# A change to a kernel

A Trainium2 kernel in raw Bass. Each change is traced through the code before it is run; then its result is given, and at the end why.

## The inputs

From the reference program:

~~~python
D_MODEL = 2048
BATCH = 1
SEQ = 256
DEPTH = 1
RMS_EPS = 1e-6
ATTN_HEADS = 16
ATTN_HEAD_DIM = 128
Q_LORA = 512
KV_LORA = 256
IDX_HEADS = 16
IDX_DIM = 64
INDEX_TOPK = 256
Q_BLOCK = 128
SSM_EXPAND = 2
SSM_INNER = SSM_EXPAND * D_MODEL
SSM_HEAD_DIM = 64
SSM_HEADS = SSM_INNER // SSM_HEAD_DIM
SSM_GROUPS = 8
SSM_HEADS_PER_GROUP = SSM_HEADS // SSM_GROUPS
SSM_STATE = 128
SSM_CONV = 4
SSM_CONV_DIM = SSM_INNER + 2 * SSM_GROUPS * SSM_STATE
SSM_CHUNK = 256
PEER_HEADS = 8
PEER_NKEYS = 128
PEER_EXPERTS = PEER_NKEYS * PEER_NKEYS
PEER_KEY_DIM = 128
PEER_TOPK = 16
PEER_BLOCK = 128
IN_WIDTHS = (Q_LORA, KV_LORA, IDX_DIM, IDX_HEADS, SSM_INNER, SSM_CONV_DIM, SSM_HEADS, D_MODEL, D_MODEL)
IN_WIDTH = sum(IN_WIDTHS)
IN_OFFSETS = tuple(int(o) for o in np.cumsum(IN_WIDTHS)[:-1])
kernel_name = "hybrid_dsa_mamba2_peer_block"
_drawn_inputs = setup_inputs
def setup_inputs(seed: int = 0) -> dict:
    key = jax.random.key(seed)
    ks = jax.random.split(key, 26)
    L = DEPTH
    f32 = jnp.float32
    def nrm(k, shape, fan_in):
        return jax.random.normal(k, shape, f32) * (fan_in ** -0.5)
    def gain(k, n):
        return 1.0 + 0.02 * jax.random.normal(k, (L, n), f32)
    dt0 = jnp.exp(jax.random.uniform(ks[13], (L, SSM_HEADS), f32, minval=float(np.log(1e-3)), maxval=float(np.log(1e-1))))
    return {
        "x": jax.random.normal(ks[0], (BATCH, SEQ, D_MODEL), f32),
        "g_norm1": gain(ks[1], D_MODEL),
        "w_in": nrm(ks[2], (L, D_MODEL, IN_WIDTH), D_MODEL),
        "g_cq": gain(ks[3], Q_LORA),
        "g_ckv": gain(ks[4], KV_LORA),
        "w_uq": nrm(ks[5], (L, Q_LORA, ATTN_HEADS * ATTN_HEAD_DIM), Q_LORA),
        "w_ukv": nrm(ks[6], (L, KV_LORA, ATTN_HEADS * 2 * ATTN_HEAD_DIM), KV_LORA),
        "g_qn": gain(ks[7], ATTN_HEAD_DIM),
        "g_kn": gain(ks[8], ATTN_HEAD_DIM),
        "w_iq": nrm(ks[9], (L, Q_LORA, IDX_HEADS * IDX_DIM), Q_LORA),
        "w_o_attn": nrm(ks[10], (L, ATTN_HEADS * ATTN_HEAD_DIM, D_MODEL), ATTN_HEADS * ATTN_HEAD_DIM),
        "conv_w": nrm(ks[11], (L, SSM_CONV, SSM_CONV_DIM), SSM_CONV),
        "conv_b": 0.02 * jax.random.normal(ks[12], (L, SSM_CONV_DIM), f32),
        "dt_bias": dt0 + jnp.log(-jnp.expm1(-dt0)),
        "a_log": jnp.log(jax.random.uniform(ks[14], (L, SSM_HEADS), f32, minval=1.0, maxval=16.0)),
        "d_skip": 1.0 + 0.1 * jax.random.normal(ks[15], (L, SSM_HEADS), f32),
        "g_ssm": gain(ks[16], SSM_INNER),
        "w_o_ssm": nrm(ks[17], (L, SSM_INNER, D_MODEL), SSM_INNER),
        "w_out": nrm(ks[18], (L, D_MODEL, D_MODEL), D_MODEL),
        "g_norm2": gain(ks[19], D_MODEL),
        "w_peer_q": nrm(ks[20], (L, D_MODEL, PEER_HEADS * 2 * PEER_KEY_DIM), D_MODEL),
        "peer_keys": nrm(ks[21], (L, PEER_HEADS, 2, PEER_NKEYS, PEER_KEY_DIM), PEER_KEY_DIM),
        "peer_u": nrm(ks[22], (L, PEER_EXPERTS, D_MODEL), D_MODEL),
        "peer_v": nrm(ks[23], (L, PEER_EXPERTS, D_MODEL), PEER_HEADS),
    }
def setup_inputs(seed=0):
    import zlib
    import numpy as np
    out = dict(_drawn_inputs(seed))
    spreads = {}
    factors = {'g_cq': 3.142,
     'g_ckv': 5.605,
     'g_qn': 6.281,
     'g_kn': 7.519,
     'g_ssm': 16.726,
     'conv_b': 3.958,
     'g_norm2': 7.468}
    for name, (base, spread) in spreads.items():
        noise = np.random.default_rng([zlib.crc32(name.encode()), seed]).standard_normal(out[name].shape)
        drawn = base * np.exp(spread * noise) if base else spread * noise
        out[name] = __import__('jax').numpy.asarray(drawn.astype(out[name].dtype))
    for name, factor in factors.items():
        out[name] = (out[name] * factor).astype(out[name].dtype)
    return out
~~~

## The kernel

This version passes the check below. Parts that the changes do not touch are left out, as marked.

~~~python
from contextlib import ExitStack
import concourse.bass as bass
from concourse import mybir
ALU = mybir.AluOpType
ACT = mybir.ActivationFunctionType
AX = mybir.AxisListType
# ... lines 7 to 12 stand in the diff
PIECE_KC = 2
RING = 4
AHEAD = RING - 1
# ... lines 16 to 21 stand in the diff
EPS = 1e-6
RSQRT_MAGIC = float(0x5F3759DF)
class Steps:
    def __init__(self, eng, sem):
        self.eng, self.sem, self.n, self.offset = eng, sem, 0, 0
    def mark(self, instruction):
        instruction.then_inc(self.sem, 1)
        self.n += 1
        return self.n
    def wait(self, n=None):
        self.eng.wait_ge(self.sem, self.offset + (self.n if n is None else n))
    def wait_apart(self, passed):
        self.wait()
        self.eng.sem_inc(passed, 1)
    def enter(self, index, per_trip, first=0):
        self.n -= first * per_trip
        self.start, self.per = self.n, per_trip
        self.offset, self.first = index * per_trip, first
# ... lines 40 to 42 left out
def hybrid_block(nc, x, g_norm1, w_in, g_cq, g_ckv, w_uq, w_ukv, g_qn, g_kn, w_iq, w_o_attn,
                 conv_w, conv_b, dt_bias, a_log, d_skip, g_ssm, w_o_ssm, w_out,
                 g_norm2, w_peer_q, peer_keys, peer_u, peer_v, out):
    T, D = x.shape[1], x.shape[2]
    NT = T // P
    KC = D // P
# ... lines 49 to 54 left out
    SH = dt_bias.shape[1]
    INNER = g_ssm.shape[1]
    SG = 8
    GH = SH // SG
    SHD = INNER // SH
# ... lines 60 to 63 left out
    PH = peer_keys.shape[1]
    NK = peer_keys.shape[3]
    PK = 16
# ... lines 67 to 76 left out
    KP = KC // PIECE_KC
# ... lines 78 to 88 left out
    G_P = 4 * KP
    n_wout = n_ssm + SG * G_P
    n_pq = n_wout + 4 * KP
    n_all = n_pq + 4 * KP
# ... lines 93 to 96 left out
    top = [(nc.sbuf_base + 63) // 64 * 64]
    most = [0]
    def sb(name, shape, dtype=F32):
        size = 4
        for s in shape[1:]:
            size *= s
        t = nc.alloc_sbuf_tensor_at(name, shape, dtype, offset=top[0])
        top[0] += (size + 31) // 32 * 32
        most[0] = max(most[0], top[0])
        return t
# ... lines 107 to 125 left out
    r_act = top[0]
    act_hi = sb("act_hi", [P, KC, T], F32R)
    act_lo = sb("act_lo", [P, KC, T], F32R)
    w_raw = sb("w_raw", [P, RING, PIECE_KC, BANK])
    w_hi = sb("w_hi", [P, RING, PIECE_KC, BANK], F32R)
    w_lo = sb("w_lo", [P, RING, PIECE_KC, BANK], F32R)
    conv_g = sb("conv_g", [P, TAPS + 1, 4])
    r_bc = top[0]
    bc_t = sb("bc_t", [P, 2 * SG, T])
    r_after_bc = top[0]
    attn_hi = sb("attn_hi", [P, HEADS, T], F32R)
    attn_lo = sb("attn_lo", [P, HEADS, T], F32R)
    r_after_attn = top[0]
# ... lines 139 to 160 left out
    top[0] = r_qi
# ... lines 162 to 164 left out
    top[0] = r_attn_end
# ... lines 166 to 168 left out
    top[0] = r_after_bc
    x_sb = sb("x_sb", [P, NT, D])
    x_junk = sb("x_junk", [P, D])
    rows = sb("rows", [P, 3, P])
    cqn = sb("cqn", [P, NT, QL])
    assert top[0] <= r_after_attn
    top[0] = r_attn_end
    ckvn = sb("ckvn", [P, NT, KVL])
    kidx2 = sb("kidx2", [P, NT, 2, IDXD])
    sp = sb("sp", [P, 8, NT * SH])
    x_junk2 = sb("x_junk2", [P, D])
    qi_lo = sb("qi_lo", [P, IDXH * IDXD // P, T], F32R)
    top[0] = r_after_bc
# ... lines 182 to 184 left out
    r_after_y = top[0]
# ... lines 186 to 202 left out
    UNITS = NT * PH
    top[0] = r_after_y
    x1 = sb("x1", [P, NT, D])
    r_keys = top[0]
    keys = sb("keys", [P, 2 * PH, P])
    top[0] = r_keys
    h2 = sb("h2", [P, NT, D])
    keys_t = sb("keys_t", [P, 2 * PH, NK])
    r_late = top[0]
    top[0] = r_bc
# ... lines 213 to 216 left out
    top[0] = r_after_bc
# ... lines 218 to 229 left out
    g_max = sb("g_max", [P, UNITS])
    g_sum = sb("g_sum", [P, UNITS])
    g_inv = sb("g_inv", [P, UNITS])
    eid = sb("eid", [P, UNITS, PK], U32)
    gate = sb("gate", [P, UNITS, PK])
    dots = sb("dots", [P, 2, PK])
# ... lines 236 to 243 stand in the diff
    top[0] = r_ident_end
    cand = sb("cand", [P, 2, PK, PK])
    pick = sb("pick", [P, 2, PK, PK])
    assert top[0] <= r_consts
    top[0] = r_act
    u_slots = sb("u_slots", [P, U_RING, D])
    r_v = top[0]
    v_slots = sb("v_slots", [P, V_RING, D])
    assert r_v == r_act + 2 * KC * T * 4 and 2 * D * 4 == RING * PIECE_KC * BANK * 4
    assert U_RING * D * 4 <= 2 * KC * T * 4
    assert top[0] <= r_after_bc and most[0] <= nc.sbuf_usable_end, most[0]
    with ExitStack() as ctx:
        def sem(name):
            return ctx.enter_context(nc.semaphore(name))
        acc = [ctx.enter_context(nc.psum_tensor(f"acc{i}", [P, 2, BANK], F32)) for i in "AB"]
        A, B = acc
        small = ctx.enter_context(nc.psum_tensor("small", [P, 2, BANK], F32))
        pair_d = ctx.enter_context(nc.psum_tensor("pair_d", [P, 2, BANK], F32))
        raw_landed = [sem(f"raw_landed{i}") for i in range(RING)]
        hi_split = sem("hi_split")
        lo_split = sem("lo_split")
        w_used = sem("w_used")
        acc_free_act = sem("acc_free_act")
        acc_free_dve = sem("acc_free_dve")
        small_full = sem("small_full")
        small_free_act = sem("small_free_act")
# ... lines 270 to 278 left out
        pool_passed = sem("pool_passed")
# ... lines 280 to 322 left out
        h2_ready = sem("h2_ready")
        unit_ids = sem("unit_ids")
        top_ready = sem("top_ready")
        gate_exp = sem("gate_exp")
        u_landed = [sem(f"u_landed{i}") for i in range(U_RING)]
        v_landed = [sem(f"v_landed{i}") for i in range(V_RING)]
        u_free = sem("u_free")
# ... lines 330 to 332 left out
        gelued = sem("gelued")
        weighed = sem("weighed")
        scaled = sem("scaled")
# ... lines 336 to 341 stand in the diff
        U_idx = U_first + 4
        U_cum = U_idx + IDXH
        U_attn = U_cum + 1
# ... lines 345 to 348 left out
        G_U, G_ACT, G_DVE = 4, 2, 2
        sf_act_g, sf_dve_g = sf_act_j + J * J_ACT, sf_dve_j + J * J_DVE
        U_late = U_ssm + SG * G_U
        sf_act_l, sf_dve_l = sf_act_g + SG * G_ACT, sf_dve_g + SG * G_DVE
# ... lines 353 to 358 left out
        af_dve_l, af_act_l = af_dve_g + 5 * SG, af_act_g + 2 * SG
# ... lines 360 to 368 left out
        def top_units(u):
            return range(2 * u, 2 * u + 2) if u < 8 else range(0)
# ... lines 371 to 377 left out
        def v_freed(r):
            return v_groups(r if r < V_IN_U else r + U_RING)
        def v_slot(n):
            if V_IN_U <= n < V_IN_U + U_RING:
                return u_slots[:, n - V_IN_U, :]
            return v_slots[:, v_ring(n) % V_RING, :]
        def v_landing(n):
# ... lines 385 to 390 stand in the diff
                    + sum(m % RING == k % RING and m <= k for m in gates))
        class At:
            def __init__(self, k, index=0, per=0):
# ... lines 394 to 396 left out
            def count(self, add=0):
# ... lines 398 to 411 left out
        def done(eng, at):
            eng.wait_ge(w_used, at.count(1))
        block = ctx.enter_context(nc.Block())
        @block.sync
        def _(sp):
            for t in range(NT):
                sp.dma_start(x_sb[:, t, :], x[0, t * P:(t + 1) * P, :]).then_inc(x_landed[t], 16)
            def piece(n, local, w, row0, col0, width=BANK):
                slot = local % RING
                if not (isinstance(n, int) and n < RING):
                    sp.wait_ge(lo_split, n - RING + 1)
                src = w[0, bass.ds(row0, PIECE_KC * P), bass.ds(col0, width)]
                sp.dma_start(w_raw[:, slot, :, 0:width],
                             src.rearrange("(k p) n -> p k n", p=P)).then_inc(raw_landed[slot], 16)
            def full_block(n, local, w, col0, width=BANK):
                for j in range(KP):
                    piece(n + j, local + j, w, j * PIECE_KC * P, col0, width)
            def gate_block(n, local, g):
                for j in range(KP):
                    slot = (local + j) % RING
# ... lines 432 to 439 left out
            for j in range(KP):
# ... lines 441 to 443 left out
                sp.dma_start(w_raw[:, n % RING, :, IN2 - SH:IN2],
                             src.rearrange("(k p) n -> p k n", p=P)).then_inc(raw_landed[n % RING], 16)
            for i, v in enumerate((dt_bias, a_log, d_skip)):
                sp.dma_start(steps_bc[:, i, :], v[0:1, :].broadcast_to([P, SH])).then_inc(steps_landed, 16)
# ... lines 448 to 462 left out
            for i, (b, k) in enumerate(YA_ORDER):
                piece(n_ya + i, i, w_o_attn, k * PIECE_KC * P, b * BANK)
            with sp.Fori(0, SG) as g:
                n = g * G_P + n_ssm
                full_block(n, 0, w_in, g * BANK + c_xbc)
                full_block(n + KP, KP, w_in, g * BANK + c_z)
                gate_block(n + 2 * KP, 2 * KP, g)
# ... lines 470 to 485 stand in the diff
            steps = Steps(pool, pool_step)
            def select(t, pattern, base, channel, fill):
                steps.wait()
                return pool.affine_select(out=t, in_=t, pattern=pattern, compare_op=ALU.is_ge, fill=fill,
                                          base=base, channel_multiplier=channel)
            steps.mark(pool.memset(ident[:, :], 0.0))
# ... lines 492 to 497 left out
            steps.wait()
            steps.mark(pool.affine_select(out=ident[:, :], in_=ident[:, :], compare_op=ALU.not_equal, fill=1.0,
                                          base=0, pattern=[[-1, P]], channel_multiplier=1))
# ... lines 501 to 508 left out
            steps.wait()
# ... lines 510 to 515 left out
            for n in range(n_bc0, n_bc0 + POOL_SPLITS):
                slot = n % RING
# ... lines 518 to 533 left out
            with pool.Fori(0, SG) as g:
# ... lines 535 to 542 left out
                pool.wait_ge(small_free_act, g * G_ACT + (sf_act_g + G_ACT))
# ... lines 544 to 552 left out
            for d in range(4):
                cols = slice(d * BANK, (d + 1) * BANK)
                pool.wait_ge(acc_free_dve, af_dve_l - 4 + d + 1)
                steps.mark(pool.tensor_tensor(yb[:, :, cols], yb[:, :, cols], gate_b[:, :, cols], ALU.mult))
                steps.wait()
                pool.tensor_tensor(ya[:, :, cols], ya[:, :, cols], yb[:, :, cols], ALU.add).then_inc(mixed, 1)
            pool.wait_ge(small_free_dve, sf_dve_l)
            pool.wait_ge(acc_free_dve, af_dve_l)
            for t in range(NT):
                pool.dma_start(x1[:, t, :], x[0, t * P:(t + 1) * P, :]).then_inc(late_landed[0], 16)
            pool.dma_start(keys[:, :, :], peer_keys[0].rearrange("h c k d -> k (h c) d")).then_inc(late_landed[1], 16)
            pool.dma_start(gain2[:, :], g_norm2[0:1, :].broadcast_to([P, D])).then_inc(late_landed[2], 16)
            def gather_u(u, k):
                n = PK * u + k
                if n >= U_RING:
# ... lines 568 to 575 stand in the diff
                    pool.wait_ge(lo_split, n_all - 2 * (1 - n))
                elif n < 6:
                    pool.wait_ge(w_used, n_all - 2 * (1 - n % 2))
                elif n < V_RING:
                    pool.wait_ge(h2_ready, NT)
                    pool.wait_ge(small_full, U_late + 20 + 4 * NT)
                if V_IN_U <= n < V_IN_U + U_RING:
                    pool.wait_ge(u_free, PK * UNITS - U_RING + n - V_IN_U + 1)
                    pool.sem_inc(pool_passed, 1)
                elif n >= V_RING:
# ... lines 586 to 594 stand in the diff
                gather_u(n // PK, n % PK)
            for n in range(PK):
                if n in FIRST_V_AT:
# ... lines 598 to 603 left out
            for n in range(len(FIRST_V_AT), PK * UNITS):
# ... lines 605 to 612 left out
                if V_IN_U - U_RING <= n < V_IN_U:
                    if n == V_IN_U - U_RING:
                        pool.wait_ge(v_ids, UNITS)
                    gather_v(n + U_RING)
        @block.scalar
        def _(act):
            def split(at):
                slot = at.k % RING
# ... lines 621 to 726 left out
            def trip(j, last=False):
# ... lines 728 to 737 left out
                for k in range(2):
                    tick(at(2 + k))
                    done(act, at(2 + k))
                    ps = (A if k == 0 else B)[:, :, :].rearrange("p t (h n) -> p t h n", h=2)
# ... lines 742 to 861 left out
            def spread_ids(u):
                act.wait_ge(unit_ids, u + 1)
                for g in range(4):
                    for i in range(4):
                        ins = act.activation(v_eid[i * GROUP:(i + 1) * GROUP, u, :, g],
                                             eid[g * GROUP:(g + 1) * GROUP, u, 4 * i:4 * i + 4], ACT.Copy)
                ins.then_inc(v_ids, 1)
            def query_scores(b):
                for t in range(NT):
                    full(U_late + 20 + NT * b + t)
                    act.activation(sc[t][:, 4 * b:4 * b + 4, :].rearrange("p c k -> p (c k)"),
                                   small[:, t, :], ACT.Copy, scale=rstd[:, t:t + 1]).then_inc(small_free_act, 1)
            for n in range(4 * KP):
# ... lines 875 to 886 left out
                if k == KP - 1:
                    done(act, At(n_pq + n))
                    act.activation(qp[:, b % 2].rearrange("p c t -> p (c t)"),
                                   (A if b % 2 == 0 else B)[:, :, :].rearrange("p b n -> p (b n)"),
                                   ACT.Copy).then_inc(acc_free_act, 1)
            query_scores(3)
            def spread_blocks():
                for g in range(4):
                    for i in range(4):
                        yield slice(i * GROUP, (i + 1) * GROUP), slice(g * GROUP, (g + 1) * GROUP), g, slice(4 * i, 4 * i + 4)
            def spread_gates(u):
                act.wait_ge(scaled, u + 1)
# ... lines 899 to 905 stand in the diff
                act.wait_ge(u_free, PK * (u + 1))
# ... lines 907 to 924 stand in the diff
            def split(at):
                slot = at.k % RING
                dve.wait_ge(hi_split, at.count(1))
                w = width_of(at)
                dve.tensor_tensor(w_lo[:, slot, :, 0:w], w_raw[:, slot, :, 0:w], w_hi[:, slot, :, 0:w].bitcast(F32),
# ... lines 930 to 933 left out
            def step(instruction):
                steps.mark(instruction)
                steps.wait()
# ... lines 937 to 1158 left out
            with dve.Fori(0, SG) as g:
# ... lines 1160 to 1217 left out
                for d in range(4):
# ... lines 1219 to 1221 left out
                    ps = (A, B, A, pair_d)[d]
# ... lines 1223 to 1231 left out
            for n in range(4 * KP):
# ... lines 1233 to 1238 left out
                if k == KP - 1:
# ... lines 1240 to 1242 left out
                    cols = slice(b * BANK, (b + 1) * BANK)
                    dve.tensor_tensor(x1[:, :, cols], x1[:, :, cols], (A, B)[b % 2][:, :, :],
                                      ALU.add).then_inc(acc_free_dve, 1)
            def top_experts(units, between):
                t, h, n = units[0] // PH, units[0] % PH, len(units)
                now = slice(units[0] % 8, units[0] % 8 + n)
                all_units = slice(units[0], units[0] + n)
                def wait():
                    steps.wait_apart(dve_passed)
# ... lines 1252 to 1280 left out
                wait()
                steps.mark(dve.tensor_copy(pair_f[:, 0:n, :, :], pair_hl[:, 0:n, :, :]))
                between()
                wait()
# ... lines 1285 to 1289 left out
                wait()
# ... lines 1291 to 1293 left out
                wait()
# ... lines 1295 to 1298 left out
                wait()
                dve.scalar_tensor_tensor(eid[:, all_units, :], part[:, 0, 0:n, :], float(NK), part[:, 1, 0:n, :],
                                         ALU.mult, ALU.add).then_inc(unit_ids, n)
            def some_dots(u, first, n):
                for k in range(first, first + n):
# ... lines 1304 to 1318 stand in the diff
                                  ALU.mult).then_inc(shared, 1)
                if u >= 2:
                    dve.wait_ge(v_free, 4 * (u - 1))
                dve.wait_ge(shared, u + 1)
                dve.tensor_tensor(weight[:, u % 2, :, :, :].rearrange("p q g i -> p (q g) i"),
                                  block_ident[:, :].unsqueeze(1).broadcast_to([P, PK, GROUP]),
                                  share_s[:, u % 2, :, :].rearrange("p q g -> p (q g)").unsqueeze(2)
# ... lines 1326 to 1339 stand in the diff
                    tick(At(n_pq + ticked[0]))
                    ticked[0] += 1
            ticked = [0]
            for n in range(FIRST_TOP + 1):
# ... lines 1344 to 1346 left out
                if n == 2:
# ... lines 1348 to 1350 left out
                    dve.sem_inc(rstd2_ready, 1)
                    dve.wait_ge(late_landed[2], 16)
                    dve.wait_ge(small_free_act, sf_act_l + 4)
                    dve.wait_ge(acc_free_dve, af_dve_l + 4)
                if 3 <= n < 3 + NT:
                    t = n - 3
                    dve.scalar_tensor_tensor(h2[:, t, :], x1[:, t, :], rstd[:, t:t + 1], gain2[:, :],
                                             ALU.mult, ALU.mult).then_inc(h2_ready, 1)
# ... lines 1359 to 1361 left out
            dve.wait_ge(h2_ready, NT)
# ... lines 1363 to 1384 left out
            for u in range(1, UNITS):
                some_dots(u, 0, 4)
                if u >= 2:
# ... lines 1388 to 1393 stand in the diff
                    some_dots(u, dotted[0], n)
                    dotted[0] += n
# ... lines 1396 to 1404 stand in the diff
            def piece(at, width, acc_out, hi, lo, kc, first, last, channels):
                slot = at.k % RING
                pe.wait_ge(lo_split, at.count(1))
                for i in range(PIECE_KC):
                    start, stop = first and i == 0, last and i == PIECE_KC - 1
                    if channels:
                        for c in range(4):
                            o = chan(acc_out, c)
                            wh = w_hi[:, slot, i, c * P:(c + 1) * P]
                            wl = w_lo[:, slot, i, c * P:(c + 1) * P]
                            ah, al = hi[:, kc + i, :], lo[:, kc + i, :]
                            pe.matmul(o, wh, ah, start=start and c % 2 == 0, stop=False, skip_group_check=True)
                            pe.matmul(o, wh, al, start=False, stop=False, skip_group_check=True)
                            ins = pe.matmul(o, wl, ah, start=False, stop=stop, skip_group_check=True)
                    else:
                        for t in range(NT):
                            o = acc_out[:, t, 0:width]
                            wh, wl = w_hi[:, slot, i, 0:width], w_lo[:, slot, i, 0:width]
                            ah, al = hi[:, kc + i, t * P:(t + 1) * P], lo[:, kc + i, t * P:(t + 1) * P]
                            pe.matmul(o, ah, wh, start=start, stop=False)
                            pe.matmul(o, ah, wl, start=False, stop=False)
                            ins = pe.matmul(o, al, wh, start=False, stop=stop)
                ins.then_inc(w_used, 1)
# ... lines 1428 to 1430 left out
            def transpose_to(out, in_, n=P):
                return pe.transpose(out, in_, ident[0:n, 0:n])
# ... lines 1433 to 1599 left out
            with pe.Fori(0, SG) as g:
# ... lines 1601 to 1625 left out
                for i in range(GH):
                    cols = slice(i * SHD, (i + 1) * SHD)
# ... lines 1628 to 1664 left out
            for n in range(4 * KP):
# ... lines 1666 to 1678 left out
                if b and k in X1_AT:
                    if n == KP + X1_AT[0]:
                        pe.wait_ge(small_free_act, sf_act_l + 4)
                    turn_x1(2 * (b - 1) + X1_AT.index(k))
            def key_scores(b):
                pe.wait_ge(acc_free_act, af_act_l + b + 1)
                for t in range(NT):
                    if b:
                        pe.wait_ge(small_free_act, sf_act_l + 4 + NT * (b - 1) + t + 1)
# ... lines 1688 to 1691 left out
            for n in range(4 * KP):
                b, k = n // KP, n % KP
                if n == 0:
                    pe.wait_ge(acc_free_dve, af_dve_l + 3)
# ... lines 1696 to 1698 left out
                if k == 0 and b:
                    pe.wait_ge(acc_free_dve, af_dve_l + 4)
                if k == 0 and b >= 2:
                    pe.wait_ge(acc_free_act, af_act_l + b - 1)
                piece(At(n_pq + n), BANK, (A, B)[b % 2], q_act_hi, q_act_lo, PIECE_KC * k, k == 0, k == KP - 1, True)
                if n < 2:
                    turn_x1(6 + n)
# ... lines 1706 to 1711 stand in the diff
                pe.wait_ge(weighed, u + 1)
                for q in range(4):
                    n = PK * u + 4 * q
                    together = 4 if n < V_PAIRS else 2
                    for first in range(0, 4, together):
                        group = range(first, first + together)
                        for g in group:
                            pe.wait_ge(*v_landing(n + g))
                        for c in range(4):
                            ps = ((A, B), (small, pair_d))[t][c // 2]
                            for g in group:
                                ins = pe.matmul(ps[g * GROUP:(g + 1) * GROUP, c % 2, :], weight[:, u % 2, q, g, :],
                                                v_slot(n + g)[:, c * BANK:(c + 1) * BANK],
                                                start=h == 0 and q == 0, stop=h == PH - 1 and q == 3)
                            if n + first == PK * UNITS - 2:
# ... lines 1727 to 1732 stand in the diff
_OUTS = [((1, 256, 2048), "float32")]
def kernel(**inputs):
    import numpy as _np
# ... lines 1736 to 1751 left out
~~~

## The check

Each version is built for the chip and then run in the instruction-level simulator with its race detector on. The run must end, and the outputs must be finite and agree with the reference within bounds. A version can fail by a data race, a semaphore race, a deadlock, NaN or inf, wrong values, a read of memory that it has not written, or a refusal by the build. The simulator fills memory that was never written with NaN and refuses most reads of bytes that still belong to an earlier tile. The race detector takes semaphore waits and drains, with what follows from them, as order. Queue order serves between TensorE's matmuls and transposes, except in the row-tile case below; on another engine it does not order a compute instruction's write after an earlier compute instruction's read, whatever the distance. It also counts as data races, when nothing orders them, two engines on one PSUM bank and 32-partition quadrant, reads included; two matmuls from different row tiles of one tiling mode into one bank and quadrant; and two Pool instructions in which different Q7 cores both read or both write the same 16 partitions, the cores being counted from each operand's start partition. A wait on an engine's compute instruction covers its earlier compute instructions. Most reads of SBUF or PSUM bytes last written under another tensor's name are refused, padding included.

## Change 1, to the kernel above

~~~diff
--- before.py
+++ after.py
@@ -7,6 +7,7 @@
 F32 = mybir.dt.float32
 F32R = mybir.dt.float32r
 I32 = mybir.dt.int32
+BF16 = mybir.dt.bfloat16
 U32 = mybir.dt.uint32
 P = 128
 BANK = 512
@@ -16,6 +17,11 @@
 U_RING = 4
 V_RING = 8
 GROUP = 32
+DENSE = 16
+TURN = 4
+HOT = 8
+HOT_RING = 6
+CHUNK = 32
 NEG = -1.0e30
 FAR = 3.0e38
 TAKEN = -3.4e38
@@ -236,8 +242,37 @@
     gelu_s = sb("gelu_s", [P, 2, PK // 4, 4])
     share_s = sb("share_s", [P, 2, PK // 4, 4])
     gm_s = sb("gm_s", [P, 2, PK // 4, 4])
+    gate_m = sb("gate_m", [P, UNITS, PK])
+    iota_k = sb("iota_k", [P, NK])
+    iota_ki = sb("iota_ki", [P, NK], I32)
     assert top[0] <= r_after_y
+    FIRST_DENSE = (NK - DENSE) * NK
+    PICKS = PH * PK
+    x1_dram = nc.dram_tensor("x1_dram", (T, D), F32, kind="Internal").ap()
+    assert DENSE * T <= NT * D and NT * PICKS == UNITS * PK
+    top[0] = r_after_y
+    dense_a = sb("dense_a", [P, DENSE, T])
+    top[0] = r_after_bc
+    h2_t = sb("h2_t", [P, KC, T])
+    r_dense = top[0]
+    dense_raw = sb("dense_raw", [P, 2, D])
+    top[0] = r_after_bc
+    x1_back = sb("x1_back", [P, NT, D])
+    top[0] = r_dense
+    hot = sb("hot", [P, HOT_RING, HOT, NK])
+    top[0] = r_keys + NT * D * 4
+    r_keys_t = top[0]
+    u_t = sb("u_t", [P, 2, TURN * P])
+    dot_junk = sb("dot_junk", [P, D], BF16)
+    top[0] = r_keys_t
+    hot_gate = sb("hot_gate", [P, 2, CHUNK, DENSE])
     top[0] = r_late
+    pick_hl = sb("pick_hl", [P, 2, UNITS * PK], U32)
+    pick_hlf = sb("pick_hlf", [P, 2, UNITS * PK])
+    pick_t = sb("pick_t", [P, 6, P])
+    assert top[0] <= r_late + 2 * PH * NK * 4
+    top[0] = r_late
+    assert r_dense + HOT_RING * HOT * NK * 4 <= r_after_bc + 2 * KC * T * 4 + 2 * PH * NK * 4
     sc = [sc_first, sb("sc_last", [P, 2 * PH, NK])]
     v_eid = sb("v_eid", [P, UNITS, PK // 4, 4], U32)
     weight = sb("weight", [P, 2, PK // 4, 4, GROUP])
@@ -336,6 +371,24 @@
         merged = sem("merged")
         summed = sem("summed")
         stored = sem("stored")
+        spilled = sem("spilled")
+        x1_landed = sem("x1_landed")
+        dense_landed = [sem(f"dense_landed{i}") for i in range(2)]
+        iota_ready = sem("iota_ready")
+        h2_turned = sem("h2_turned")
+        h2_copied = sem("h2_copied")
+        ut_full = sem("ut_full")
+        ut_copied = sem("ut_copied")
+        ut_used = sem("ut_used")
+        d_taken = sem("d_taken")
+        picks_ready = sem("picks_ready")
+        picks_turned = sem("picks_turned")
+        picks_back = sem("picks_back")
+        hot_gated = sem("hot_gated")
+        hot_ready = sem("hot_ready")
+        hot_used = sem("hot_used")
+        a_ready = sem("a_ready")
+        dense_used = sem("dense_used")
         U_turn_x = 1
         S0_dve = 1 + 8
         U_first = 9
@@ -385,6 +438,13 @@
             if V_IN_U <= n < V_IN_U + U_RING:
                 return u_landed[n - V_IN_U], (PK * UNITS // U_RING + 1) * 16
             return v_landed[v_ring(n) % V_RING], (v_ring(n) // V_RING + 1) * 16
+        U_TURNS = D // (TURN * P)
+        CHUNKS = T // CHUNK
+        HOTS = CHUNK // HOT
+        PICKS_AT, CHUNKS_AT, DENSE_V_AT = 33, 36, 44
+        MERGE_DOT, HOT_DOT, GATED_LAG = 151, 164, 11
+        def dense_u(period):
+            return period // 2 if period < 2 * DENSE and period % 2 else None
         def gate_loads(trips, k):
             gates = range(2 * KP, 3 * KP)
             return (trips * sum(m % RING == k % RING for m in gates)
@@ -470,16 +530,38 @@
                 for d in range(4):
                     for k in range(2):
                         piece(n + 3 * KP + 2 * d + k, 2 * d + k, w_o_ssm, g * BANK + k * PIECE_KC * P, d * BANK)
-            for base, w in ((n_wout, w_out), (n_pq, w_peer_q)):
-                with sp.Fori(0, 2) as d:
-                    for k in range(2):
-                        full_block(d * (2 * KP) + (base + k * KP), k * KP, w, d * (2 * BANK) + k * BANK)
-            sp.wait_ge(merged, 2)
-            sp.dma_start(out[0, 0:P, :], x1[:, 0, :]).then_inc(stored, 16)
+            with sp.Fori(0, 2) as d:
+                for k in range(2):
+                    full_block(d * (2 * KP) + (n_wout + k * KP), k * KP, w_out, d * (2 * BANK) + k * BANK)
+            for i in range(4 * KP):
+                piece(n_pq + i, i, w_peer_q, i % KP * PIECE_KC * P, i // KP * BANK)
+                if i == RING + 2:
+                    sp.wait_ge(acc_free_dve, af_dve_l + 4)
+                    for t in range(NT):
+                        sp.dma_start(x1_dram[t * P:(t + 1) * P, :], x1[:, t, :]).then_inc(spilled, 16)
+            def dense_block(table, i):
+                rows = slice(FIRST_DENSE + i * NK, FIRST_DENSE + (i + 1) * NK)
+                sp.dma_start(dense_raw[:, i % 2, :], table[0, rows, :]).then_inc(dense_landed[i % 2], 16)
+            sp.wait_ge(w_used, n_all)
+            for i in range(DENSE):
+                if i >= 2:
+                    sp.wait_ge(ut_full, U_TURNS * (i - 1))
+                dense_block(peer_u, i)
+            sp.wait_ge(ut_used, U_TURNS * DENSE)
+            sp.wait_ge(spilled, 16 * NT)
+            for t in range(NT):
+                sp.dma_start(x1_back[:, t, :], x1_dram[t * P:(t + 1) * P, :]).then_inc(x1_landed, 16)
+            sp.wait_ge(hot_used, CHUNKS * HOTS)
+            for i in range(DENSE):
+                if i >= 2:
+                    sp.wait_ge(dense_used, i - 1)
+                dense_block(peer_v, i)
+            sp.wait_ge(merged, 4)
+            sp.dma_start(out[0, 0:P, :], x1_back[:, 0, :]).then_inc(stored, 16)
             for c in range(4):
                 cols = slice(c * BANK, (c + 1) * BANK)
-                sp.wait_ge(merged, 2 + c + 1)
-                sp.dma_start(out[0, P:2 * P, cols], x1[:, 1, cols]).then_inc(stored, 16)
+                sp.wait_ge(merged, 4 + c + 1)
+                sp.dma_start(out[0, P:2 * P, cols], x1_back[:, 1, cols]).then_inc(stored, 16)
             sp.wait_ge(stored, 16 * 5)
         @block.gpsimd
         def _(pool):
@@ -568,8 +650,8 @@
                     pool.wait_ge(u_free, n - U_RING + 1)
                     pool.sem_inc(pool_passed, 1)
                 pool.indirect_dma_start(u_slots[:, n % U_RING, :], None, peer_u[0],
-                                        bass.IndirectOffsetOnAxis(ap=eid[:, u, k:k + 1], axis=0)
-                                        ).then_inc(u_landed[n % U_RING], 16)
+                                        bass.IndirectOffsetOnAxis(ap=eid[:, u, k:k + 1], axis=0),
+                                        bounds_check=FIRST_DENSE - 1, oob_is_err=False).then_inc(u_landed[n % U_RING], 16)
             def gather_v(n):
                 u, m = n // PK, n % PK
                 if n < 2:
@@ -586,9 +668,13 @@
                     pool.wait_ge(v_free, v_freed(v_ring(n) - V_RING))
                     pool.sem_inc(pool_passed, 1)
                 pool.indirect_dma_start(v_slot(n), None, peer_v[0],
-                                        bass.IndirectOffsetOnAxis(ap=v_eid[:, u, m // 4, m % 4:m % 4 + 1], axis=0)
-                                        ).then_inc(v_landing(n)[0], 16)
+                                        bass.IndirectOffsetOnAxis(ap=v_eid[:, u, m // 4, m % 4:m % 4 + 1], axis=0),
+                                        bounds_check=FIRST_DENSE - 1, oob_is_err=False).then_inc(v_landing(n)[0], 16)
             pool.wait_ge(w_used, n_pq)
+            steps.mark(pool.iota(iota_ki[:, :], pattern=[[1, NK]], base=0, channel_multiplier=0))
+            steps.wait()
+            pool.sem_inc(pool_passed, 1)
+            pool.tensor_copy(iota_k[:, :], iota_ki[:, :]).then_inc(iota_ready, 1)
             def next_u(n):
                 if n % PK == 0:
                     pool.wait_ge(unit_ids, n // PK + 1)
@@ -899,7 +985,7 @@
                 if u >= 2:
                     act.wait_ge(weighed, u - 1)
                 for lanes, tokens, g, picks in spread_blocks():
-                    act.activation(gm_s[lanes, u % 2, :, g], gate[tokens, u, picks], ACT.Copy)
+                    act.activation(gm_s[lanes, u % 2, :, g], gate_m[tokens, u, picks], ACT.Copy)
             def unit_gelu(u):
                 if u:
                     spread_gates(u)
@@ -907,18 +993,51 @@
                 for lanes, tokens, g, picks in spread_blocks():
                     ins = act.activation(gelu_s[lanes, u % 2, :, g], dots[tokens, u % 2, picks], ACT.Gelu)
                 ins.then_inc(gelued, 1)
-                if u == 0:
-                    spread_ids(1)
-                for v in top_units(u + 1):
+            def selected(u):
+                for v in top_units(u):
                     unit_softmax(v)
                     spread_ids(v)
+            def copy_h2(r):
+                act.wait_ge(h2_turned, r + 1)
+                act.activation(h2_t[:, 2 * r:2 * r + 2, :].rearrange("p c t -> p (c t)"), small[:, r % 2, :],
+                               ACT.Copy).then_inc(h2_copied, 1)
+            def dense_block(b):
+                for c in range(U_TURNS):
+                    n = U_TURNS * b + c
+                    act.wait_ge(ut_full, n + 1)
+                    if n >= 2:
+                        act.wait_ge(ut_used, n - 1)
+                    act.activation(u_t[:, n % 2, :], small[:, n % 2, :], ACT.Copy).then_inc(ut_copied, 1)
+                act.wait_ge(ut_used, U_TURNS * (b + 1))
+                act.activation(dense_a[:, b, :], pair_d[:, 0, b % 2 * T:(b % 2 + 1) * T], ACT.Gelu).then_inc(d_taken, 1)
+            def dense_blocks(period):
+                if dense_u(period) is not None:
+                    dense_block(dense_u(period))
+            def copy_picks():
+                act.wait_ge(picks_turned, 1)
+                act.activation(pick_t[:, 0:4, :].rearrange("p c t -> p (c t)"), A[:, 0, :], ACT.Copy).then_inc(picks_back, 1)
+                act.activation(pick_t[:, 4:6, :].rearrange("p c t -> p (c t)"), A[:, 1, 0:T], ACT.Copy).then_inc(picks_back, 1)
             for g in range(4):
                 lanes = slice(g * GROUP, (g + 1) * GROUP)
                 act.activation(block_ident[lanes, :], ident[lanes, lanes], ACT.Copy)
             spread_gates(0)
             unit_softmax(1)
+            unit_gelu(0)
+            spread_ids(1)
+            act.wait_ge(w_used, n_all)
+            for r in range(KC // 2):
+                copy_h2(r)
+            act.wait_ge(spilled, 16 * NT)
             for u in range(UNITS):
-                unit_gelu(u)
+                selected(u + 1)
+                for q in (0, 1):
+                    dense_blocks(4 * u + q)
+                if 4 * u + 1 == PICKS_AT:
+                    copy_picks()
+                if u + 1 < UNITS:
+                    unit_gelu(u + 1)
+                for q in (2, 3):
+                    dense_blocks(4 * u + q)
         @block.vector
         def _(dve):
             steps = Steps(dve, dve_step)
@@ -1304,15 +1423,20 @@
                     i = PK * u + k
                     dve.wait_ge(u_landed[i % U_RING], (i // U_RING + 1) * 16)
                     slot = u_slots[:, i % U_RING, :]
-                    dve.tensor_tensor_reduce(slot, slot, h2[:, u // PH, :], 1.0, 0.0, ALU.mult, ALU.add,
-                                             dots[:, u % 2, k:k + 1]).then_inc(u_free, 1)
+                    if i == PK:
+                        dve.wait_ge(small_free_act, sf_act_l + 4 + 4 * NT)
+                    dve.tensor_tensor_reduce(dot_junk[:, :] if i >= PK else slot, slot, h2[:, u // PH, :], 1.0, 0.0,
+                                             ALU.mult, ALU.add, dots[:, u % 2, k:k + 1]).then_inc(u_free, 1)
+                    after_dot(i)
             def scale_gates(units):
                 n = slice(units[0], units[-1] + 1)
                 dve.wait_ge(gate_exp, units[-1] + 1)
+                dve.wait_ge(unit_ids, units[-1] + 1)
                 step(dve.reciprocal(g_inv[:, n], g_sum[:, n]))
-                dve.tensor_tensor(gate[:, n, :], gate[:, n, :],
-                                  g_inv[:, n].unsqueeze(2).broadcast_to([P, len(units), PK]),
-                                  ALU.mult).then_inc(scaled, len(units))
+                step(dve.tensor_tensor(gate[:, n, :], gate[:, n, :],
+                                       g_inv[:, n].unsqueeze(2).broadcast_to([P, len(units), PK]), ALU.mult))
+                dve.scalar_tensor_tensor(gate_m[:, n, :], eid[:, n, :], float(FIRST_DENSE), gate[:, n, :],
+                                         ALU.is_lt, ALU.mult).then_inc(scaled, len(units))
             def weights_of(u):
                 dve.wait_ge(gelued, u + 1)
                 dve.tensor_tensor(share_s[:, u % 2, :, :], gelu_s[:, u % 2, :, :], gm_s[:, u % 2, :, :],
@@ -1326,14 +1450,68 @@
                                   .broadcast_to([P, PK, GROUP]), ALU.mult).then_inc(weighed, 1)
             def merge_first():
                 dve.wait_ge(v_free, 4 * PH)
+                dve.wait_ge(x1_landed, 16 * NT)
+                add_first()
+            def add_first():
                 for i, ps in enumerate((A, B)):
-                    cols = x1[:, 0, i * 2 * BANK:(i + 1) * 2 * BANK]
+                    cols = x1_back[:, 0, i * 2 * BANK:(i + 1) * 2 * BANK]
                     dve.tensor_tensor(cols, cols, ps[:, :, :].rearrange("p b n -> p (b n)"),
                                       ALU.add).then_inc(merged, 1)
+            def merge_dense():
+                dve.wait_ge(dense_used, DENSE)
+                dve.wait_ge(merged, 2)
+                add_first()
+            def picks_of():
+                ids = eid[:, :, :].rearrange("p u k -> p (u k)")
+                steps.mark(dve.tensor_scalar(pick_hl[:, 0, :], ids, 7, None, ALU.logical_shift_right))
+                step(dve.tensor_scalar(pick_hl[:, 1, :], ids, NK - 1, None, ALU.bitwise_and))
+                steps.mark(dve.tensor_scalar(pick_hlf[:, 0, :], pick_hl[:, 0, :], -float(NK - DENSE), None, ALU.add))
+                step(dve.tensor_copy(pick_hlf[:, 1, :], pick_hl[:, 1, :]))
+                dve.sem_inc(picks_ready, 1)
+            def gates_of(k):
+                now = slice(CHUNK * k % P, CHUNK * k % P + CHUNK)
+                t = CHUNK * k // P
+                hg = hot_gate[:, k % 2, :, :]
+                if k == 0:
+                    dve.wait_ge(ut_used, U_TURNS * DENSE)
+                    dve.wait_ge(picks_back, 2)
+                if k >= 2:
+                    dve.wait_ge(hot_used, HOTS * (k - 1))
+                step(dve.tensor_tensor(hg, pick_t[:, t, now].unsqueeze(2).broadcast_to([P, CHUNK, DENSE]),
+                                       iota_k[:, 0:DENSE].unsqueeze(1).broadcast_to([P, CHUNK, DENSE]), ALU.is_equal))
+                dve.tensor_tensor(hg, hg, pick_t[:, 4 + t, now].unsqueeze(2).broadcast_to([P, CHUNK, DENSE]),
+                                  ALU.mult).then_inc(hot_gated, 1)
+            def hot_of(j):
+                t, first = HOT * j // P, HOT * j % P
+                if j >= HOT_RING:
+                    dve.wait_ge(hot_used, j - HOT_RING + 1)
+                dve.tensor_tensor(hot[:, j % HOT_RING, :, :],
+                                  pick_t[:, 2 + t, first:first + HOT].unsqueeze(2).broadcast_to([P, HOT, NK]),
+                                  iota_k[:, :].unsqueeze(1).broadcast_to([P, HOT, NK]),
+                                  ALU.is_equal).then_inc(hot_ready, 1)
+            def weigh_dense(k):
+                dve.wait_ge(hot_used, HOTS * (k + 1))
+                a = dense_a[:, :, CHUNK * k:CHUNK * (k + 1)]
+                dve.tensor_tensor(a, a, (A, B)[k % 4 // 2][:, k % 2, 0:CHUNK * DENSE]
+                                  .rearrange("p (t b) -> p b t", b=DENSE), ALU.mult).then_inc(a_ready, 1)
+            def after_dot(i):
+                if i == MERGE_DOT:
+                    merge_first()
+                j = i - HOT_DOT
+                if 0 <= j < CHUNKS * HOTS:
+                    if j == 0:
+                        dve.wait_ge(iota_ready, 1)
+                    if j % HOTS == 0:
+                        gates_of(j // HOTS)
+                    hot_of(j)
+                if j >= GATED_LAG and (j - GATED_LAG) % HOTS == 0 and (j - GATED_LAG) // HOTS < CHUNKS:
+                    if j == GATED_LAG:
+                        dve.wait_ge(d_taken, DENSE)
+                    weigh_dense((j - GATED_LAG) // HOTS)
             def merge_last():
                 for c in range(4):
                     dve.wait_ge(summed, c + 1)
-                    cols = x1[:, 1, c * BANK:(c + 1) * BANK]
+                    cols = x1_back[:, 1, c * BANK:(c + 1) * BANK]
                     dve.tensor_tensor(cols, cols, (small, pair_d)[c // 2][:, c % 2, :], ALU.add).then_inc(merged, 1)
             def next_tick():
                 if ticked[0] < 4 * KP:
@@ -1388,6 +1566,8 @@
                     weights_of(u - 1)
                     if top_units(u - 1):
                         scale_gates(top_units(u - 1))
+                        if u == PH:
+                            picks_of()
                 dotted = [4]
                 def next_dots():
                     n = 1 if u == 1 else 2
@@ -1396,9 +1576,8 @@
                 if top_units(u):
                     top_experts(top_units(u), next_dots)
                 some_dots(u, dotted[0], PK - dotted[0])
-                if u == PH + 2:
-                    merge_first()
             weights_of(UNITS - 1)
+            merge_dense()
             merge_last()
         @block.tensor
         def _(pe):
@@ -1706,6 +1885,90 @@
                 if k == SCORES_AT and b:
                     key_scores(b - 1)
             key_scores(3)
+            def turn_h2(r):
+                if r >= 2:
+                    pe.wait_ge(h2_copied, r - 1)
+                for i in range(2):
+                    for t in range(NT):
+                        ins = transpose_to(small[:, r % 2, i * T + t * P:i * T + (t + 1) * P],
+                                           h2[:, t, (2 * r + i) * P:(2 * r + i + 1) * P])
+                ins.then_inc(h2_turned, 1)
+            def dense_dots(b):
+                def turn_u(c):
+                    n = U_TURNS * b + c
+                    if n >= 2:
+                        pe.wait_ge(ut_copied, n - 1)
+                    for i in range(TURN):
+                        first = (TURN * c + i) * P
+                        ins = transpose_to(small[:, n % 2, i * P:(i + 1) * P], dense_raw[:, b % 2, first:first + P])
+                    ins.then_inc(ut_full, 1)
+                pe.wait_ge(dense_landed[b % 2], (b // 2 + 1) * 16)
+                turn_u(0)
+                for c in range(U_TURNS):
+                    n = U_TURNS * b + c
+                    if c + 1 < U_TURNS:
+                        turn_u(c + 1)
+                    pe.wait_ge(ut_copied, n + 1)
+                    if c == 0 and b >= 2:
+                        pe.wait_ge(d_taken, b - 1)
+                    for i in range(TURN):
+                        kc = TURN * c + i
+                        ins = pe.matmul(pair_d[:, 0, b % 2 * T:(b % 2 + 1) * T], u_t[:, n % 2, i * P:(i + 1) * P],
+                                        h2_t[:, kc, :], start=kc == 0, stop=kc == KC - 1)
+                    ins.then_inc(ut_used, 1)
+            def turn_picks():
+                pe.wait_ge(picks_ready, 1)
+                pe.wait_ge(scaled, UNITS)
+                pe.wait_ge(merged, 2)
+                for c in range(2):
+                    for t in range(NT):
+                        at = (NT * c + t) * P
+                        transpose_to(A[:, 0, at:at + P], pick_hlf[:, c, t * PICKS:(t + 1) * PICKS])
+                for t in range(NT):
+                    ins = transpose_to(A[:, 1, t * P:(t + 1) * P],
+                                       gate[:, t * PH:(t + 1) * PH, :].rearrange("p u k -> p (u k)"))
+                ins.then_inc(picks_turned, 1)
+            def dense_gates(k):
+                if k == 0:
+                    pe.wait_ge(picks_back, 2)
+                if k >= 4:
+                    pe.wait_ge(a_ready, k - 3)
+                pe.wait_ge(hot_gated, k + 1)
+                o = (A, B)[k % 4 // 2][:, k % 2, :]
+                for j in range(HOTS * k, HOTS * (k + 1)):
+                    pe.wait_ge(hot_ready, j + 1)
+                    for i in range(HOT):
+                        n = (HOT * j + i) % CHUNK
+                        ins = pe.matmul(o[:, n * DENSE:(n + 1) * DENSE], hot[:, j % HOT_RING, i, :],
+                                        hot_gate[:, k % 2, n, :], start=True, stop=True)
+                    ins.then_inc(hot_used, 1)
+            def dense_sums(i):
+                if i == 0:
+                    pe.wait_ge(a_ready, CHUNKS)
+                pe.wait_ge(dense_landed[i % 2], (DENSE // 2 + i // 2 + 1) * 16)
+                for t in range(NT):
+                    for c in range(4):
+                        ps = ((A, B), (small, pair_d))[t][c // 2]
+                        ins = pe.matmul(ps[:, c % 2, :], dense_a[:, i, t * P:(t + 1) * P],
+                                        dense_raw[:, i % 2, c * BANK:(c + 1) * BANK],
+                                        start=t == 0 and i == 0, stop=t == 0 and i == DENSE - 1, skip_group_check=True)
+                ins.then_inc(dense_used, 1)
+            def beside(period):
+                if period == 0:
+                    pe.wait_ge(h2_ready, NT)
+                    for r in range(KC // 2):
+                        turn_h2(r)
+                    pe.wait_ge(h2_copied, KC // 2)
+                if dense_u(period) is not None:
+                    dense_dots(dense_u(period))
+                if period == 2 * DENSE - 1:
+                    pe.wait_ge(d_taken, DENSE)
+                if period == PICKS_AT:
+                    turn_picks()
+                if 0 <= period - CHUNKS_AT < CHUNKS:
+                    dense_gates(period - CHUNKS_AT)
+                if 0 <= period - DENSE_V_AT < DENSE:
+                    dense_sums(period - DENSE_V_AT)
             pe.wait_ge(small_free_act, sf_act_l + 4 + 4 * NT)
             for u in range(UNITS):
                 t, h = u // PH, u % PH
@@ -1727,6 +1990,7 @@
                                 ins.then_inc(summed, 1)
                         if n + first < PK * UNITS - 2:
                             ins.then_inc(v_free, 1)
+                    beside(4 * u + q)
 _INS = ["x", "g_norm1", "w_in", "g_cq", "g_ckv", "w_uq", "w_ukv", "g_qn", "g_kn", "w_iq", "w_o_attn",
         "conv_w", "conv_b", "dt_bias", "a_log", "d_skip", "g_ssm", "w_o_ssm", "w_out",
         "g_norm2", "w_peer_q", "peer_keys", "peer_u", "peer_v"]
~~~

### Trace

1. The diff, in order.
   - Constants, including DENSE=16, HOT=8, HOT_RING=6 and CHUNK=32.
   - SBUF: `gate_m`, `iota_k` and `iota_ki` before `r_after_y`; `dense_a` over `x1`; `h2_t` and `x1_back` at `r_after_bc`; `dense_raw` and `hot` at `r_dense`; `u_t`, `dot_junk` and `hot_gate` over `keys_t`; `pick_*` over `sc_last`. `x1_dram` is in DRAM.
   - Eighteen semaphore names, and period constants.
   - SP: unrolled w_peer_q pieces, spill of x1, dense loads, new output waits.
   - Pool: iota, and bounded gathers.
   - ACT: gates from `gate_m`, `copy_h2`, `dense_block`, `copy_picks`, new order.
   - DVE: `dot_junk`, masked gates, picks, hot rows, merges.
   - PE: `beside(period)` after every q, with work in small, pair_d, A and B.

2. Space. `h2_t` is 16·256·4 = 16384 bytes, so `r_dense` is 16384 past `r_after_bc`. `hot` is 6·8·128·4 = 24576, ending at 40960; the assertion's right side is 32768+8192 = 40960, equal. `u_t` (4096) plus `dot_junk` (4096) fill `keys_t`'s 8192. `hot_gate` is 2·32·16·4 = 4096, over `u_t` only. The picks take 2048+2048+3072 = 7168 of 8192. `dense_a` is 16384, the size of x1.

3. Can `dense_a` overwrite a live x1? ACT waits `spilled` 32 before any block, and `copy_h2` followed `h2_turned`, which follows `h2_ready`. `w_used` at n_all covers the x1 turns on PE. `h2_t` and `dense_raw` come after `w_used` n_all, so the last use of q_act is over. `x1_back` waits `ut_used` 64, the last read of `h2_t`.

4. Does SP stall itself? It waits `acc_free_dve` at i = 6, with seven w_peer_q pieces issued. Splits run at most AHEAD = 3 ahead of the last w_out adds, so their raw data is present. Slots i%4 match the old `k*KP + j` because KP is 8.

5. Dense dots. PE's `turn_u(n)` writes small bank n%2 after `ut_copied` n-1, so copy n-2 is over. `u_t` slot n%2 is rewritten after `ut_used` n-1. Both halves of `pair_d[:, 0]` share a bank: can the Gelu of block b-1 meet the matmuls of b? The explicit wait is only `d_taken` b-1, which covers b-2. But PE also waits `ut_copied` 4b+1, set by an ACT copy queued after that Gelu, and the check says such a wait covers earlier instructions. The bank is therefore not shared in time. The second half's start clears bits, not data, as the Trainium skill's PSUM page states; block b-1 has no further accumulation.

6. Unit 8 starts in small and pair_d. Period 31 waits `d_taken` 16, and all copies preceded `ut_used` 64.

7. Picks. `picks_of` runs at u = 8, after `top_units(7)` = 14, 15. Rows are id>>7 minus 112 and id&127; each RAW goes through `step`. PE waits `picks_ready`, `scaled` 16 and `merged` 2 before writing A. Column order 0,1 / 2,3 / 4,5 matches `pick_t[:, t]`, `2 + t`, `4 + t`. `dense_gates` gives out[j, 16n+b]; `weigh_dense` views it as "p b t". Each start=True matmul writes its own 16 columns and never accumulates, so cleared bits are harmless. Bank k%4 is rewritten after `a_ready` k-3.

8. Hot ring: `hot_of(j)` waits `hot_used` j-5; `hot_gate` waits 4(k-1). The first hot write follows `ut_used` 64, so `dense_raw` is free. SP reloads `dense_raw` after `hot_used` 32.

9. Deadlock. The pool loop lines are partly left out. The pool loop is one run of PK u gathers around `FIRST_V_AT`, with v gathers 0 and 1 in it; after that u leads v by about 20, a number that the left-out lines carry.
   - Weights of unit u-1 (DVE loop u) need unit_gelu(u-1), behind ACT period 4(u-2)+1, needing v 16(u-2)+7. Pool is held at u gather 16u+8, with v issued to about 16u-12: enough.
   - Dot 151: `merge_first` needs PE period 31 and v 127; u gathers reach 155, v about 136: enough. ACT reaches block 15 after unit_gelu(8), which needs 144 dots.
   - Dot 164: `picks_back` needs period 33 and v 135; v is issued to about 149. `merged` 2 came at dot 151.
   - Dot 174 (j=10): `hot_used` 5 needs period 37, v 151; v reaches about 159. Dot 186 (j=22): 17 needs period 40, v 163; about 171.
   - PE period 44 waits `a_ready` 8, from j = 39, dot 203. Consumed v is 179, so v 187 is issued and u is near 207. Even a lead of 16 suffices.
   No cycle appears.

10. Dense sums. A and B start at i=0, t=0; small and pair_d continue unit 8's sum with start=False. The last dense block is at period 59, before the final `summed` at 63. `merge_dense` waits `dense_used` 16 and `merged` 2. Totals are 2+2+4 = 8, and SP waits 4, then 5..8. `dense_landed` goes to 8·16 for u, then on for v.

11. `dot_junk`: its first write at i = PK waits `small_free_act` +4+8, so key_scores(3) has read `keys_t`. It is never read. Writes of neighbouring dots are write after write on one in-order engine; the check's stated exception concerns a write after a read. The output is bf16, but the sum goes to fp32 `dots`.

12. Masking. `gate_m` is (eid < 14336)·gate; `scale_gates` now waits `unit_ids`. The gathers skip ids above 14335. Does a skipped row leave stale bytes? Yes: in the first trips u_slots holds act_hi/act_lo values and v_slots holds weight pieces. These are finite, so Gelu times 0 and weight 0 times a row give 0. Products written back into a slot occur only for i < 16, at most four deep, and stay finite; later dots leave the slot alone.

13. Is that stale row a refused read? About one id in eight is dense, so skipped rows in slot 0 are practically certain. By name, those bytes were last written as `act_hi`. Whether a bounded gather claims its whole destination for `u_slots`, or only the landed rows, is not in the printed lines, and the Trainium skill does not say. The instruction's destination is the whole slot, which makes full claiming plausible. It stays an open risk of kind G.

14. Pool iota: iota into int32, `steps.wait`, then a copy on the same cores' partitions; DVE waits `iota_ready`. This comes after `w_used` n_pq.

15. Weighing. The handshakes, bank turns and numeric periods all close, and each dense expert is counted once. The riskiest new access is the dot over a slot with skipped rows. Its value is neutralised by `ALU.is_lt` into `gate_m`; ownership of the bytes is the remaining doubt. The forecast is a pass, with G as the alternative.

Verdict before the run: it passes the check (chance of passing: 66 in 100).

### Result

The version produced NaN or inf.

~~~text
NonfiniteError: v_slots_172 has 40 nan elements, 0.06103515625%
~~~

## Trying a fix

The message gives 40 NaN; 40 / 0.0006103515625 is 65536, one `[128, 512]` read, the size of PE's bank of `v_slot(n)`. Step 12 took stale v rows for weight pieces. `w_raw`, `w_hi` and `w_lo` hold 49152 bytes, exactly slots 0 to 5; slot 6 starts at `conv_g`. With TAPS likely 4 it has 80 bytes, padded to 96: 16 bytes, four floats, never written. Ten skipped rows give 40. The added `bounds_check=FIRST_DENSE - 1` on the v gather leaves those rows unfilled, and weight 0 times NaN is NaN. A repair can put finite bytes there before the first gather into that slot. Slot 7 also lies outside the weight pieces, so both are cleared, after the waits that already free them and complete before the DMA is issued.

~~~diff
--- before.py
+++ after.py
@@ -662,4 +662,7 @@
                     pool.wait_ge(h2_ready, NT)
                     pool.wait_ge(small_full, U_late + 20 + 4 * NT)
+                    if n == 6:
+                        steps.mark(pool.memset(v_slots[:, 6:8, :], 0.0))
+                        steps.wait()
                 if V_IN_U <= n < V_IN_U + U_RING:
                     pool.wait_ge(u_free, PK * UNITS - U_RING + n - V_IN_U + 1)
~~~

Rows skipped in slots 6 and 7 now read zero, and later gathers leave either zeros or earlier `peer_v` rows, so the products with weight 0 are finite. The memset uses the waits that gathers 6 and 7 already share, and `steps.wait` orders it before both DMAs; no space or semaphore total of another engine changes. The remaining risk is a fault that the NaN hid: the dense periods, the hot ring or the merges have not yet been shown to run. Chance of passing: 76 in 100.

The patched version failed with a data race.

~~~text
RaceCondition: Single-core race (core 0)
WRITE(dot_junk_161) without proper synchronization with prior op WRITE(dot_junk_161) which is DVE instruction #1467, but this WRITE is only synchronized with DVE instructions through #1465.
Prior Instruction I-7602 : DVE TENSOR_TENSOR_REDUCE wait:S[small_free_act]>=60 out=[dt.bfloat16@dot_junk_161_set:[[2048, 128], [1, 2048]], dt.float32@dots_148_set+16:[[32, 128], [1, 1]]] in=[dt.float32@u_slots_171_set:[[8192, 128], [1, 2048]], dt.float32@h2_126_set:[[4096, 128], [1, 2048]], 0, 1] isa_opcode=174 verify=True op_name=TENSOR_TENSOR_REDUCE rd1_en=True subdim=0 shape=CustomDveShape.TTSS imm2=0.0 row=1 perf_max=0 stateful=False 
[cut]
~~~

### A second try, on top of the first

The NaN is gone, and another fault that it hid now shows. The prior write, with its wait on `small_free_act` and output at `dots` offset 16, is dot i = PK. The next `tensor_tensor_reduce` also writes the whole of `dot_junk`, but is synchronized only through DVE #1465, while that write is #1467. The rest is cut. Change 1 sent all dots from PK on to this one row, replacing slots that a DMA handshake orders. Step 11 called these neighbouring writes ordered by the engine's queue; the check wants completion. Each later dot must therefore wait for the dot before it. `u_free` already rises by one per dot, so i increments mean that dots 0 to i-1 are complete. Writing back into the slot would compound products in skipped rows, and `keys_t` has no space for another full row.

~~~diff
--- before.py
+++ after.py
@@ -1429,4 +1429,6 @@
                     if i == PK:
                         dve.wait_ge(small_free_act, sf_act_l + 4 + 4 * NT)
+                    elif i > PK:
+                        dve.wait_ge(u_free, i)
                     dve.tensor_tensor_reduce(dot_junk[:, :] if i >= PK else slot, slot, h2[:, u // PH, :], 1.0, 0.0,
                                              ALU.mult, ALU.add, dots[:, u % 2, k:k + 1]).then_inc(u_free, 1)
~~~

Before dot i only DVE has raised `u_free`, exactly i times, so the wait is always satisfied by queued work and adds no cycle. It orders every pair of writes to `dot_junk`; the next increment follows the wait on the same queue. No total or space changes. In-place merges and gate writes printed elsewhere already have waits. The remaining risk is a later race or a refused read in the dense periods, which no run has yet reached. Chance of passing: 74 in 100.

The patched version passed the check.

The run confirms both patches together in the simulator; the patched version was not run on a chip. The memset fills the unwritten words and the `u_free` wait orders the `dot_junk` writes, so both faults are cured. No printed line reads `dot_junk`, so the order of its writes could not change an output; the second patch meets the check's demand for order and mends no wrong value. Clearing slot 7 was not tested alone. `TAPS` as 4 rests on a left-out line. The fixed `6:8` should follow the layout, or an assertion should guard it.

## Why change 1 failed

The check's text decides the first fault: the simulator fills memory that was never written with NaN. The alignment in `sb` makes such memory between two tensors. Before the change, an unbounded gather overwrote all 128 rows of a slot, so the padding never reached the matmul. A chip reads whatever the padding holds, so it is harmed only if that is inf or NaN.

The second fault has its own rule: the check takes semaphore waits and drains, with what follows from them, as order; queue order serves between TensorE's matmuls and transposes, except in the row-tile case, and does not order two conflicting compute instructions of another engine. Two Vector writes to one row therefore need a wait or a drain between them, or an order that follows from one. Before the change each product went back into its own slot, and `u_free` and `u_landed` ordered the reuse of that slot.

The trace in hindsight. Step 12 went wrong: "v_slots holds weight pieces. These are finite". It treated all eight slots as weight storage without laying them out, although the printed order puts `conv_g` and then `bc_t` after the three weight buffers. The step had correctly seen that skipped rows stay stale and that safety rests on finiteness.

Step 13 turned to ownership of the bytes in `u_slots` and left kind G open. The patched version keeps both bounded gathers and passes, so that doubt was unfounded for this check.

Step 15 carried the slip on: it named the dot over a slot with skipped rows as the riskiest access, while the operand that failed first was the matmul's read of `v_slots`.

Step 11 closed the `dot_junk` writes with "one in-order engine". It read the check's sentence on a write after a read as the only exception to an order that other engines do not get. The second run refused those writes once the NaN was gone.

To carry over. When a gather may skip rows, lay every ring slot over the buffers it aliases, in bytes and alignment padding included, and ask whether each word was ever written; a zero weight does not remove a NaN. When an engine other than TensorE sends outputs to one shared junk row, this check wants its writes ordered too, even if nothing reads them.
